# A change to a kernel

A Trainium2 kernel in raw Bass. Each change is traced through the code before it is run; then its result is given, and at the end why.

## The inputs

From the reference program:

~~~python
D_MODEL = 1024
BATCH = 1
SEQ = 512
DEPTH = 2
HEAD_DIM = 64
BLOCK = 128
A_Q_HEADS = 8
A_KV_HEADS = 2
A_GROUP = A_Q_HEADS // A_KV_HEADS
A_WINDOW = 128
B_HEADS = 8
C_HEADS = 16
C_PATTERNS = ((128, 1), (512, 4), (2048, 16))
MEM_LEN = 256
X_HEADS = 4
X_HEAD_DIM = D_MODEL // X_HEADS
D_FF = 2816
RMS_EPS = 1e-6
A_Q_W = A_Q_HEADS * HEAD_DIM
A_KV_W = A_KV_HEADS * HEAD_DIM
B_W = B_HEADS * HEAD_DIM
EVEN_IN = A_Q_W + 2 * A_KV_W + 3 * B_W
EVEN_MIX = A_Q_W + B_W
ODD_IN = 3 * C_HEADS * HEAD_DIM
ODD_MIX = C_HEADS * HEAD_DIM
DEPTH_2 = 1
D_RNN = 1024
N_RNN_BLOCKS = 16
RNN_BLOCK = D_RNN // N_RNN_BLOCKS
CONV_WIDTH = 4
LRU_C = 8.0
N_HEADS = 16
N_KV_HEADS = 4
ROT_DIM = HEAD_DIM // 4
ROPE_THETA = 500000.0
N_IDX_HEADS = 8
IDX_DIM = 64
IDX_ROT_DIM = IDX_DIM // 4
TOPK_MAX = 256
Q_BLOCK = 128
D_FF_2 = -(-8 * D_MODEL // (3 * 256)) * 256
EPS = 1e-6
D_IN = sum(IN_SPLITS)
_drawn_inputs = setup_inputs
def setup_inputs(seed=0):
    out = dict(first_inputs(seed))
    for name, value in second_inputs(seed + 1).items():
        if name != "x":
            out[name + "_2"] = value
    return out
def setup_inputs(seed=0):
    import zlib
    import numpy as np
    out = dict(_drawn_inputs(seed))
    spreads = {}
    factors = {'ev_q_gain': 6.151,
     'ev_k_gain': 6.383,
     'od_q_gain': 5.528,
     'od_k_gain': 5.283,
     'xa_norm': 6.424,
     'xa_mem_norm': 4.963,
     'xa_q_gain': 6.896,
     'xa_k_gain': 6.875,
     'ffn2_norm': 2.851,
     'rg_b_a_2': 64.0,
     'rg_b_x_2': 64.0,
     'idx_k_ln_b_2': 31.0,
     'norm_mix_pre_2': 4.854,
     'conv_b_2': 3.711,
     'idx_k_ln_g_2': 8.0,
     'norm_mix_post_2': 8.0,
     'norm_ffn_pre_2': 6.181,
     'norm_ffn_post_2': 8.0}
    for name, (base, spread) in spreads.items():
        noise = np.random.default_rng([zlib.crc32(name.encode()), seed]).standard_normal(out[name].shape)
        drawn = base * np.exp(spread * noise) if base else spread * noise
        out[name] = __import__('jax').numpy.asarray(drawn.astype(out[name].dtype))
    for name, factor in factors.items():
        out[name] = (out[name] * factor).astype(out[name].dtype)
    return out
~~~

## The kernel

This version passes the check below. Parts that the changes do not touch are left out, as marked.

~~~python
from contextlib import ExitStack
import numpy as np
import concourse.bass as bass
from concourse import mybir
F32 = mybir.dt.float32
F32R = mybir.dt.float32r
ALU = mybir.AluOpType
AF = mybir.ActivationFunctionType
AX = mybir.AxisListType.X
P = 128
S = 512
NT = S // P
D = 1024
KD = D // P
FF = 2816
KF = FF // P
# ... lines 17 to 21 left out
NRAW = 4
NW = 4
AHEAD = 3
class Flag:
# ... lines 26 to 28 left out
    def sem(self, who):
        if who not in self.sems:
            self.sems[who] = self.new(f"{self.name}_{who}")
        return self.sems[who]
class Made:
    def __init__(self, engine, ins):
        self.engine, self.ins, self.place = engine, ins, None
    def then_inc(self, flag, key, by=1):
        e = self.engine
        sem = flag.sem(e.name)
        e.count[sem] = e.count.get(sem, 0) + by
        e.steps += 1
        self.place = (sem, e.count[sem], e.name if by == 1 else None, e.steps)
        if self.ins is not None:
            self.ins.then_inc(sem, by)
        return self.also(flag, key)
# ... lines 45 to 48 left out
class Engine:
# ... lines 50 to 52 left out
    def wait_ge(self, flag, key):
        if self.e is None:
            return
        sem, value, who, place = flag.at[key]
        if who is not None:
            if self.seen.get(who, 0) >= place:
                return
            self.seen[who] = place
        else:
            if self.seen.get(sem, 0) >= value:
                return
            self.seen[sem] = value
        self.e.wait_ge(sem, value)
# ... lines 66 to 72 left out
    def activation(self, *a, **k):
        return self.made(lambda e: e.activation(*a, **k))
# ... lines 75 to 94 left out
    def max(self, *a, **k):
        return self.made(lambda e: e.max(*a, **k))
# ... lines 97 to 102 left out
    def dma_start(self, *a, **k):
        return Made(self, None if self.e is None else self.e.dma_start(*a, **k))
# ... lines 105 to 137 left out
def gemm_table(T):
    def gate_up(name, wg, wu):
        return (name, KD, [[(wg, c, 256, "h", "A"), (wu, c, 256, "h", "A")] for c in range(0, FF, 256)])
    def rows(name, w, K, widths, a="h", form="B", c0=0):
        groups = []
# ... lines 143 to 147 left out
    for l in range(2):
# ... lines 149 to 164 left out
        G.append(rows(f"f2d{l}", T["ffn2_w_down"][l], KF, [512, 512], "f", "A"))
    w = T["w_in_2"][0]
    G.append(rows("idx", w, KD, [292] * 2, c0=3584))
    G.append(rows("qkv", w, KD, [512] * 3, c0=2048))
    G.append(("rnn", KD, [[(w, c, 256, "h", "A"), (w, 1024 + c, 256, "h", "A")] for c in range(0, 1024, 256)]))
    G.append(("ya", KD, [[seg] for c in range(0, 1024, 512)
                         for seg in ((w, 4168 + c, 512, "h", "A"), (T["w_rnn_out_2"][0], c, 512, "y", "A"))]))
    G.append(rows("gb", w, KD, [512] * 2, form="A", c0=5192))
    G.append(rows("yb", T["w_att_out_2"][0], KD, [512] * 2, form="A"))
    G.append(rows("wo", T["w_o_2"][0], KD, [512] * 2, "y", "A"))
    G.append(gate_up("f3u", T["w_ffn_gate_2"][0], T["w_ffn_up_2"][0]))
    G.append(rows("f3d", T["w_ffn_down_2"][0], KF, [512, 512], "f"))
# ... lines 177 to 185 left out
CAUSAL, CAUSAL_W = widths(lambda i: (0, i + 1), NT)
# ... lines 187 to 190 left out
def program(nc, T, out):
# ... lines 192 to 196 left out
    def flag(name):
        return Flag(lambda n: ctx.enter_context(nc.semaphore(n)), name)
    bank = [ctx.enter_context(nc.psum_tensor(f"ps{i}", [P, 512], F32)) for i in range(8)]
    xT = sb("xT", [P, KD, S])
    h_at = nc.sbuf_base
    hTh = sb("hTh", [P, KD, S], F32R)
    hTl = sb("hTl", [P, KD, S], F32R)
    raw = [sb(f"raw{i}", [P, 2, 512]) for i in range(NRAW)]
    wh = [sb(f"wh{i}", [P, 2, 512], F32R) for i in range(NW)]
    wl = [sb(f"wl{i}", [P, 2, 512], F32R) for i in range(NW)]
# ... lines 207 to 209 left out
    half = sb("half", [P, 8])
# ... lines 211 to 220 left out
        return rc[:, 4 + t:5 + t]
    base = in_step(nc.sbuf_base)
    def par(name):
        o, w = PRM[name]
        return prm[:, o:o + w]
    def mis(name):
        o, w = MISC[name]
        return misc[:, o:o + w]
    ident = mis("ident")
    def hT(key):
        return Act(hTh, hTl, S, ("h", key))
    raw_in = [flag(f"raw_in{i}") for i in range(NRAW)]
# ... lines 233 to 238 stand in the diff
    ones_in = flag("ones_in")
    squared, rated, scaled, turned = flag("squared"), flag("rated"), flag("scaled"), flag("turned")
    stat_gone, xn_gone = flag("stat_gone"), flag("xn_gone")
    gated, gate_gone, prod = flag("gated"), flag("gate_gone"), flag("prod")
    put, tmp_gone = flag("put"), flag("tmp_gone")
    step, ended = flag("step"), flag("ended")
    scored, maxed, expd, masked, normed, valued = (flag(n) for n in ("scored", "maxed", "expd", "masked", "normed", "valued"))
    opened, ones_set = flag("opened"), flag("ones_set")
    table_in, gain_in = flag("table_in"), flag("gain_in")
    mem_in = [[flag(f"mem_in{l}{t}") for t in range(2)] for l in range(2)]
    bias_in = [flag(f"bias_in{i}") for i in range(4)]
    y_out = flag("y_out")
    GEMMS = gemm_table(T)
    spec = {g[0]: g for g in GEMMS}
    first, home, stream = {}, {}, []
    side_ = 0
    for name, K, groups in GEMMS:
        first[name] = len(stream)
        for g, segs in enumerate(groups):
            if g or name not in BESIDE.values():
# ... lines 259 to 264 stand in the diff
    def blocks_of(name, g):
        _, K, groups = spec[name]
        got = [[kp] for kp in range(K // 2)]
        if g == len(groups) - 1 and name not in BESIDE:
            got[-2:] = [[K // 2 - 2, K // 2 - 1]]
        return got
    def chunk(n):
        return sum(s[2] for s in stream[n][0])
    def handover(e, key):
        leave(e, key)
        if e.name != "pe":
            enter(e, key)
    def leave(e, key):
# ... lines 278 to 283 left out
    def first_weights(e, kk):
        (segs, _), o = stream[0], 0
        for w, c, width, _, _ in segs:
            e.dma_start(raw[0][:, kk, o:o + width], w[kk * P:(kk + 1) * P, c:c + width]).then_inc(
                raw_in[0], 0 if kk else "half", 16)
            o += width
    def act_loads(act):
        first_weights(act, 0)
        act.dma_start(ident, T["misc"][:, 0:P]).then_inc(ident_in, 0, 16)
        act.dma_start(prm[:, 0:8], T["prm"][:, 0:8]).then_inc(prm_in, "first gain", 16)
    def sp_weights(sp):
        sp.dma_start(x_rows[:, :, 0:256], x_in_rows[:, :, 0:256]).then_inc(x_in[0], 0, 16)
        first_weights(sp, 1)
        sp.dma_start(x_rows[:, :, 256:512], x_in_rows[:, :, 256:512]).then_inc(x_in[1], 0, 16)
        sp.wait_ge(x_in[0], 0)
        for n, (segs, kp) in enumerate(stream):
            if not n:
                continue
            if n == 2:
                sp.dma_start(prm[:, 8:], T["prm"][:, 8:]).then_inc(prm_in, 0, 16)
                sp.dma_start(x_rows[:, :, 512:], x_in_rows[:, :, 512:]).then_inc(x_in[2], 0, 16)
            elif n == 3:
                sp.dma_start(misc[:, P:], T["misc"][:, P:]).then_inc(const_in, 0, 16)
# ... lines 307 to 313 stand in the diff
                o += width
    def act_first(act, kk):
        key = 0 if kk else "half"
        act.wait_ge(raw_in[0], key)
        act.activation(wh[0][:, kk, 0:chunk(0)], raw[0][:, kk, 0:chunk(0)], AF.Copy).then_inc(w_hi, key)
        act.split = 1
    def dve_first(dve, kk):
        key = 0 if kk else "half"
        dve.wait_ge(raw_in[0], key)
        dve.wait_ge(w_hi, key)
        dve.tensor_tensor(wl[0][:, kk, 0:chunk(0)], raw[0][:, kk, 0:chunk(0)], wh[0][:, kk, 0:chunk(0)].bitcast(F32),
                          ALU.subtract).then_inc(w_lo, key)
        dve.split = 1
    def act_split(act, upto):
        while act.split <= min(upto, len(stream) - 1):
            n = act.split
            W = chunk(n)
            act.wait_ge(raw_in[n % NRAW], n)
# ... lines 332 to 341 stand in the diff
            if n >= NW:
                dve.wait_ge(w_used, n - NW)
# ... lines 344 to 349 stand in the diff
    def pe_products(pe, name, acts, side=lambda g, kp: None):
        _, K, groups = spec[name]
        n = first[name]
        for g, segs in enumerate(groups):
            jobs, o = [], 0
            for _, _, width, a, form in segs:
                A = acts[a]
                if form == "A":
                    jobs += [(A, "A", slice(o + j * P, o + (j + 1) * P), slice(0, A.n)) for j in range(width // P)]
                else:
                    jobs += [(A, "B", slice(o, o + width), slice(t * P, (t + 1) * P)) for t in range(A.n // P)]
# ... lines 361 to 367 stand in the diff
                if not g and len(block) == 1:
                    order = [(k, j, qs) for k in ks for qs in ([range(3)] if k[0] == K - 1 else [range(2), range(2, 3)])
                             for j in range(len(jobs))]
                for (k, m, kk), j, qs in order:
                    A, form, wc, tc = jobs[j]
                    b = home[name, g] + j
                    if m == 0 and kk:
                        pe.wait_ge(w_lo, 0)
                    if 0 in qs:
                        pe.wait_ge(hi_done, (A.key, k, 0))
                    if k == 0 and 0 in qs:
                        if b in pe.held:
                            pe.wait_ge(drained, pe.held[b])
                        pe.held[b] = (name, g, j)
                    Wh, Wl = wh[m % NW][:, kk, wc], wl[m % NW][:, kk, wc]
                    Ah, Al = A.hi[:, k, tc], A.lo[:, k, tc]
                    M = (wc.stop - wc.start) if form == "B" else A.n
                    full, used = k == K - 1, kk == 1 and j == len(jobs) - 1
                    parts = ((Wh, Ah), (Wl, Ah), (Wh, Al)) if form == "A" else ((Ah, Wh), (Ah, Wl), (Al, Wh))
                    for q in qs:
# ... lines 388 to 390 left out
                        ins = pe.matmul(bank[b][:, 0:M], p0, p1, start=k == 0 and q == 0, stop=k == K - 1 and q == 2)
# ... lines 392 to 402 left out
    def act_gemm(act, name, evict, side=lambda g, kp: None):
        n = first[name]
# ... lines 405 to 412 left out
    def dve_gemm(dve, name, evict, side=lambda g, kp: None):
        n = first[name]
# ... lines 415 to 429 left out
    def none(*_):
        pass
    def pool_rstd(pool, src, dst, scale, key):
        pool.tensor_scalar(dst, src, scale, EPS, ALU.mult, ALU.add).then_inc(step, ("rstd", key))
        pool.wait_ge(half_set, 0)
        pool.wait_ge(step, ("rstd", key))
        return pool.tensor_tensor(dst, dst, half[:, 0:dst.shape[1]], ALU.pow).then_inc(rated, key)
    def act_hi(act, src, A, k, cols, gone, scale=None):
        if gone is not None:
            act.wait_ge(w_used, last_chunk(gone))
        if scale is None:
            ins = act.activation(A.hi[:, k, cols], src, AF.Copy)
        else:
            ins = act.activation(A.hi[:, k, cols], src, AF.Copy, scale=scale)
        return ins.then_inc(hi_done, (A.key, k, cols.start))
    def dve_lo(dve, src, A, k, cols, scale=None):
        dve.wait_ge(hi_done, (A.key, k, cols.start))
        hi = A.hi[:, k, cols].bitcast(F32)
        if scale is None:
            ins = dve.tensor_tensor(A.lo[:, k, cols], src, hi, ALU.subtract)
        else:
            ins = dve.scalar_tensor_tensor(A.lo[:, k, cols], src, scale, hi, ALU.mult, ALU.subtract)
        return ins.then_inc(lo_done, (A.key, k))
    stat_order = ["f1u0", "mem0", "mem1", "f3d"]
    stat_before = dict(zip(stat_order[1:], stat_order))
    norm_gain = {"f1u0": par("ffn1_norm0"), "in0": par("mix_norm0"), "f2u0": par("ffn2_norm0"), "f1u1": par("ffn1_norm1"),
                 "in1": par("mix_norm1"), "f2u1": par("ffn2_norm1"), "idx": par("norm_mix_pre"), "f3u": par("norm_ffn_pre"),
                 "xa0": par("xa_norm0"), "xa1": par("xa_norm1")}
    h_before = {"in0": "f1u0", "f1u1": "f2u0", "in1": "f1u1", "idx": "f2u1", "f3u": "yb"}
    no_spread = ("xa0", "xa1", "in1")
    def rate_bank(N):
        return 4 - home[N, 0] + 3
    def act_square(act, N, src, c):
        act.wait_ge(x_ready, (src, c))
        if c >= 2:
            act.wait_ge(step, (N, "sum", max(c - 2, 1)))
        else:
            xn_wait(act, N, 0)
        act.activation(sq[c % 2], xT[:, c, :], AF.Square).then_inc(squared, (N, c))
    def act_upper(act, N, src, c, gone):
        act.wait_ge(x_ready, (src, c))
        act.wait_ge(w_used, gone)
# ... lines 472 to 480 stand in the diff
            ins = pool.tensor_tensor(total, sq[0] if c == 1 else total, sq[c % 2], ALU.add).then_inc(step, (N, "sum", c))
        if upto == KD:
            ins.also(xn_gone, (N, 0))
    def pe_sums(pe, N, b, parts, gone=()):
        if b in pe.held:
            pe.wait_ge(drained, pe.held[b])
        pe.held[b] = ("sums", N)
        pe.wait_ge(ones_in, 0)
        for t in range(NT):
            for n, (part, flag_, key) in enumerate(parts):
                pe.wait_ge(flag_, key)
                ins = pe.matmul(bank[b][:, t:t + 1], part[:, t * P:(t + 1) * P], ones[:, 0:1], start=n == 0,
# ... lines 493 to 496 left out
    def dve_means(dve, N, b):
        dve.wait_ge(summed, ("sums", N))
        dve.tensor_scalar(rc[:, 0:4], bank[b][:, 0:4], 1.0 / D, EPS, ALU.mult, ALU.add).then_inc(step, (N, "mean")).also(
            drained, ("sums", N))
    def pool_power(pool, N):
        pool.wait_ge(half_set, 0)
        pool.wait_ge(step, (N, "mean"))
        pool.tensor_tensor(rc[:, 4:8], rc[:, 0:4], half[:, 0:4], ALU.pow).then_inc(rated, N)
# ... lines 505 to 516 left out
    def pe_rates(pe, N, g, kp):
        if (g, kp) == (0, 2) and N not in ("f1u0", "f3u"):
            pe_sums(pe, N, rate_bank(N), [(total, step, (N, "sum", KD - 1))], (1,))
# ... lines 520 to 526 left out
    def act_rates(act, N, g, kp, R):
        if (g, kp) == (0, 3):
            act.wait_ge(summed, ("R", N))
            act.activation(R[:, :], bank[rate_bank(N)][:, :], AF.Copy).then_inc(put, ("R", N)).also(drained, ("R", N))
# ... lines 531 to 533 left out
    def pe_warm(pe, b, count):
        pe.wait_ge(ones_in, 0)
        for _ in range(count):
# ... lines 537 to 552 left out
        for i, _ in enumerate(pe_products(pe, "f1u0", {"h": hT("f1u0")}, side), 1):
# ... lines 554 to 558 left out
    def act_start(act):
        def upper(c):
            act.wait_ge(turned, ("x", c))
            act.wait_ge(prm_in, "first gain")
# ... lines 563 to 586 left out
        for c in range(4, KD):
            act.wait_ge(lo_done, (hT("f1u0").key, c))
            act.activation(xT[:, c, :], bank[x_bank(c)][:, :], AF.Copy).then_inc(x_ready, ("x", c)).also(drained, ("x", c))
    def dve_start(dve):
# ... lines 591 to 609 left out
        dve.tensor_scalar(rc[:, 0:4], stat[:, 0:4], 1.0 / D, EPS, ALU.mult, ALU.add).then_inc(step, ("f1u0", "mean")).also(
# ... lines 611 to 618 left out
    def xn_wait(e, user, b):
        if user in xn_before:
            e.wait_ge(xn_gone, (xn_before[user], b % 2))
    def dve_add(dve, name, scale, N=None):
        def evict(g):
            lower = N is not None and (g or N in h_before)
            for j in range(4):
# ... lines 626 to 628 left out
                dve.scalar_tensor_tensor(xT[:, c, :], bank[home[name, g] + j][:, :], scale, xT[:, c, :], ALU.mult,
                                         ALU.add).then_inc(x_ready, (name, c)).also(drained, (name, g, j))
# ... lines 631 to 658 left out
    def act_heads(act, name, g, tmp, nt, nh, hd, width, gone, N=None):
# ... lines 660 to 662 left out
        for t in range(nt):
# ... lines 664 to 667 left out
            scale = 1.0 if N is None else rate(t)
            act.activation(tmp[:, t, 0:width], b[:, 0:width], AF.Copy, scale=scale).then_inc(put, (name, g, t))
            if t >= 2:
                act.wait_ge(step, (name, g, "sum", t - 2))
            else:
                xn_wait(act, user, t)
            act.activation(xn[t % 2][:, 0:nh * hd], b[:, 0:nh * hd], AF.Square, scale=scale).then_inc(squared, (name, g, t)).also(
                drained, (name, g, t))
    def dve_head_sums(dve, name, g, ss, nt, nh, hd, behind=lambda t: None):
        for t in range(nt):
            dve.wait_ge(squared, (name, g, t))
            dve.tensor_reduce(ss[:, t, 0:nh], xn[t % 2][:, 0:nh * hd].rearrange("p (h d) -> p h d", h=nh), AX,
                              ALU.add).then_inc(step, (name, g, "sum", t)).also(xn_gone, (f"{name}:{g}", t % 2))
            dve.wait_ge(step, (name, g, "sum", t))
            dve.tensor_scalar(ss[:, t, 0:nh], ss[:, t, 0:nh], 1.0 / hd, EPS, ALU.mult, ALU.add).then_inc(
                step, (name, g, "mean", t))
            behind(t)
    def pool_head_rates(pool, name, g, ss, nt, nh, hd):
        pool.wait_ge(half_set, 0)
        for t in range(nt):
            pool.wait_ge(step, (name, g, "mean", t))
            pool.tensor_tensor(ss[:, t, 0:nh], ss[:, t, 0:nh], half[:, 0:nh], ALU.pow).then_inc(rated, (name, g, t))
# ... lines 690 to 725 left out
    def put_turned(e, dst_of, src, spans, group, done):
        at = 0
        for i in group:
            k0, k1, _, W = spans[i]
# ... lines 730 to 735 left out
        def __init__(self, H, tiles, groups, qT, kT, qkey, kkey, kv_of, V, vkeys, out, bias=None, sink=None):
# ... lines 737 to 741 left out
    class Stage:
# ... lines 743 to 772 left out
        def scores(self, g, n, u):
            A, at = self.seq[g][0], 0
            for i in A.groups[n]:
                W = A.spans[i][3]
# ... lines 777 to 788 left out
        def keep(self, g, u, i, skip=0):
            _, _, o, W = CAUSAL[i]
            return self.q[(2 * g + u) % 4][:, o + i + skip:o + i + skip + W]
        def slot_wait(self, e, g, u):
            if g >= 2:
                e.wait_ge(turned, (self.tag, g - 2, len(self.seq[g - 2][0].groups) - 1, u))
    def pe_stage(pe, T_, before, after, hand):
# ... lines 796 to 805 left out
        def scores(g, n):
# ... lines 807 to 817 left out
            for both in zip(T_.scores(g, n, 0), T_.scores(g, n, 1)):
                for u, (i, W, dst) in enumerate(both):
                    k0, k1, _, _ = A.spans[i]
# ... lines 821 to 824 left out
        def turn(g, u, part):
            A, _ = T_.seq[g]
# ... lines 827 to 860 left out
        for _ in range(96 * T_.last):
# ... lines 862 to 891 left out
        for _ in after:
            pass
    def act_stage(act, T_, evict):
# ... lines 895 to 907 left out
        def sigmoids(g, n):
# ... lines 909 to 911 left out
            for u in range(2):
# ... lines 913 to 917 left out
                for i, W, src in T_.scores(g, n, u):
                    act.activation(T_.keep(g, u, i), src, AF.Sigmoid, scale=-1.0).then_inc(expd, (tag, g, u, i)).also(
                        drained, (tag, g, "s", n, u))
        def copies(g, u, part):
            A, _ = T_.seq[g]
# ... lines 923 to 928 left out
        def upper(g):
            A, s = T_.seq[g]
            act.wait_ge(valued, (tag, g))
            act.wait_ge(w_used, first[T_.next] - 4 + (A.base + s) // 2)
# ... lines 933 to 959 left out
    def pool_stage(pool, T_):
        tag = T_.tag
        for g, (A, _) in enumerate(T_.seq):
            if A.stick:
                for group in A.groups:
                    for u in range(2):
                        for i in group:
                            W = A.spans[i][3]
# ... lines 968 to 973 left out
    def dve_stage(dve, T_, evict):
# ... lines 975 to 994 left out
        def divide(g, u):
            A, _ = T_.seq[g]
            den, es, rd = (T_.small(g, u, k) for k in range(2, 5))
            dve.wait_ge(expd, (tag, g, u))
            if A.sink is not None:
                dve.tensor_tensor(den, den, es, ALU.add).then_inc(step, (tag, g, u, "d"))
# ... lines 1001 to 1007 left out
        def breaks(g, u):
            A, _ = T_.seq[g]
            for group in A.groups:
                for i in group:
                    W = A.spans[i][3]
                    rev = T_.keep(g, u, i)[:, ::-1]
                    dve.wait_ge(masked, (tag, g, u, i))
                    dve.tensor_tensor_scan(rev, rev, T_.zero[:, 0:1].to_broadcast([P, W]), 1.0, ALU.mult,
                                           ALU.add).then_inc(step, (tag, g, u, i))
# ... lines 1017 to 1041 left out
    class Whole:
        groups = [[0, 1], [2, 3]]
# ... lines 1044 to 1084 left out
    def whole_turned(e, A, h, n):
# ... lines 1086 to 1088 left out
        put_turned(e, A.pt[h % 2], bank[A.tv + n], WHOLE, A.groups[n], (A.tag, h, n)).also(drained, (A.tag, h, "t", n))
# ... lines 1090 to 1107 left out
    def dve_whole(dve, A, finish, then):
        for s in range(A.H + 3):
# ... lines 1110 to 1119 left out
            if s < A.H:
# ... lines 1121 to 1131 left out
                dve.tensor_scalar(nm, mx, -A.scale, None, ALU.mult).then_inc(maxed, (A.tag, s))
# ... lines 1133 to 1194 left out
    def act_mix(act, g):
        for j in range(4):
# ... lines 1197 to 1200 left out
            else:
                xn_wait(act, "wo", 0)
# ... lines 1203 to 1226 left out
    def dve_mix(dve, g):
# ... lines 1228 to 1234 left out
        if g:
            b = home["wo", 1]
            dve.wait_ge(summed, ("most sums", "wo"))
            dve.tensor_scalar(rc[:, 0:4], bank[home["f3u", 0] + 1][:, 0:4], 1.0 / D, EPS, ALU.mult, ALU.add).then_inc(
# ... lines 1239 to 1241 left out
            dve.scalar_tensor_tensor(rc[:, 0:4], bank[b][:, 0:4], 1.0 / D, rc[:, 0:4], ALU.mult, ALU.add).then_inc(
                step, ("wo", "mean")).also(drained, ("sums", "wo"))
            dve.wait_ge(rated, "wo")
            dve_split(dve, first["f3u"] + 2)
            dve.wait_ge(summed, ("R", "wo"))
            for c in range(KD):
                if c == 4:
                    dve_split(dve, first["f3u"] + 3)
                dve.wait_ge(step, ("mix", c))
                ins = dve.tensor_tensor(GB[:, c, :], GB[:, c, :], bank[b][:, :], ALU.mult).then_inc(step, ("mixed", c))
                if c == KD - 1:
# ... lines 1253 to 1255 left out
                dve.tensor_tensor(xT[:, c, :], xT[:, c, :], GB[:, c, :], ALU.add).then_inc(x_ready, ("wo", c))
# ... lines 1257 to 1259 left out
            dve_lower(dve, "f3u", KD - 1)
    x_back = sb("x_back", [P, NT, D], F32, Area(h_at))
    post_gain = sb("post_gain", [P, D], F32, Area(h_at + 16384))
    def back_bank(u):
        return 4 - home["f3d", 0] + u
# ... lines 1265 to 1275 left out
    def act_back(act, g, kp):
        if g == 0 and kp in (1, 2, 4, 5):
            t = (1, 2, 4, 5).index(kp)
            act.wait_ge(w_used, last_chunk("f3u"))
            for u in range(2):
                act.wait_ge(turned, ("back", t, u))
                act.activation(x_back[:, t, 512 * u:512 * u + 512], bank[back_bank(2 * (t % 2) + u)][:, :], AF.Copy).then_inc(
                    put, ("back", t)).also(drained, ("back", t, u))
    y0 = [xn[t // 2][:, 512 * (t % 2):512 * (t % 2) + 512] for t in range(NT)]
    y1 = [ffns["f3"].sg[i][:, :] for i in range(2)]
    sq3 = [ffns["f3"].pr[i][:, :] for i in range(2)]
    def act_post(act, g):
        act.wait_ge(w_used, last_chunk("f3u"))
        for t in range(NT):
            act.wait_ge(summed, ("f3d", g, t))
            act.wait_ge(stat_gone, stat_before["f3d"])
            if t >= 2:
                act.wait_ge(squared, ("f3d", g, t - 2))
            elif g:
                act.wait_ge(squared, ("f3d", 0, t + 2))
            else:
# ... lines 1297 to 1305 stand in the diff
            pool.wait_ge(step, ("f3d", "mean", t))
            pool.tensor_tensor(r, r, half[:, 0:1], ALU.pow).then_inc(rated, ("f3d", t))
    def dve_post(dve, g):
        dve.wait_ge(gain_in, 0)
        xn_wait(dve, "f3d", 0)
        xn_wait(dve, "f3d", 1)
        for t in range(NT):
            r, part = stat[:, 8 + t:9 + t], stat[:, 4 * g + t:4 * g + t + 1]
            dve.wait_ge(squared, ("f3d", g, t))
            if not g:
                dve.tensor_scalar(r, part, 1.0 / D, EPS, ALU.mult, ALU.add).then_inc(step, ("f3d", "part", t))
                dve.tensor_tensor(y0[t], bank[home["f3d", 0] + t][:, :], post_gain[:, 0:512], ALU.mult).then_inc(
                    step, ("f3d", "y0", t))
                continue
            dve.wait_ge(step, ("f3d", "part", t))
            dve.scalar_tensor_tensor(r, part, 1.0 / D, r, ALU.mult, ALU.add).then_inc(step, ("f3d", "mean", t))
            if t >= 2:
                dve.wait_ge(x_ready, ("f3d", t - 2, 1))
            dve.tensor_tensor(y1[t % 2], bank[home["f3d", 1] + t][:, :], post_gain[:, 512:], ALU.mult).then_inc(
                step, ("f3d", "y1", t))
            dve.wait_ge(rated, ("f3d", t))
            dve.wait_ge(put, ("back", t))
            for u, y in enumerate((y0[t], y1[t % 2])):
                dve.wait_ge(step, ("f3d", f"y{u}", t))
                at = x_back[:, t, 512 * u:512 * u + 512]
                dve.scalar_tensor_tensor(at, y, r, at, ALU.mult, ALU.add).then_inc(x_ready, ("f3d", t, u))
    def pool_recurrence(pool):
# ... lines 1333 to 1335 left out
        pool.tensor_scalar(la[:, 2, :], la[:, 0, :], 2.0, None, ALU.add).then_inc(step, "la 2+e")
# ... lines 1337 to 1341 left out
        for n in range(17, 0, -2):
# ... lines 1343 to 1346 left out
            pool.tensor_scalar(la[:, 4, :], la[:, 4, :], 1.0 / n, None, ALU.add).then_inc(step, ("la sum", n))
# ... lines 1348 to 1353 left out
        pool.tensor_tensor(coef[:, :], la[:, 4, :], la[:, 1, :], ALU.add).then_inc(step, "coef")
# ... lines 1355 to 1361 left out
    def act_recurrence(act):
        act.wait_ge(step, "la abs")
        act.activation(la[:, 0, :], la[:, 0, :], AF.Exp, scale=-1.0).then_inc(step, "la exp")
# ... lines 1365 to 1403 left out
    def act_in0(act):
# ... lines 1405 to 1412 left out
        def evict(g):
# ... lines 1414 to 1417 left out
            elif g == 2:
                for t in range(1, NT, 2):
                    act.wait_ge(summed, ("in0", g, t))
                    act.activation(e_vb[:, t, :], bank[home["in0", g] + t][:, :], AF.Copy, scale=rate(t)).then_inc(
# ... lines 1422 to 1508 left out
    def act_in1(act):
# ... lines 1510 to 1514 left out
        def evict(g):
# ... lines 1516 to 1518 left out
            for t in range(1, NT, 2):
                act.wait_ge(summed, ("in1", g, t))
                act.activation(o_v[:, t, 512 * (g - 4):512 * (g - 3)], bank[home["in1", g] + t][:, :], AF.Copy,
                               scale=rate(t)).then_inc(
# ... lines 1523 to 1659 left out
    def act_kv(act, C):
# ... lines 1661 to 1666 left out
        def evict(g):
# ... lines 1668 to 1672 left out
            act.activation(C.v[:, 1, 512 * g:512 * (g + 1)], bank[home[C.kv, g] + 1][:, :], AF.Copy).then_inc(
# ... lines 1674 to 1839 left out
    def act_idx(act):
        handover(act, "sparse")
        def evict(g):
            for t in range(NT):
                b = bank[home["idx", g] + t]
                act.wait_ge(summed, ("idx", g, t))
                act.wait_ge(rated, "idx")
                if g == 0:
                    act.activation(tq[:, t, 0:292], b[:, 0:292], AF.Copy, scale=rate(t)).then_inc(drained, ("idx", g, t))
                else:
                    act.activation(ti[:, t, 0:72], b[:, 220:292], AF.Copy, scale=rate(t)).then_inc(put, ("idx", 1, t))
                    act.activation(tq[:, t, 292:512], b[:, 0:220], AF.Copy, scale=rate(t)).then_inc(
                        put, ("idx", 0, t)).also(drained, ("idx", g, t))
# ... lines 1853 to 1856 left out
    def dve_idx_stats(dve):
        for t in range(NT):
            dve.wait_ge(put, ("idx", 1, t))
# ... lines 1860 to 1862 left out
    def dve_idx_norm(dve):
        for t in range(NT):
# ... lines 1865 to 1871 left out
            dve.tensor_tensor(k, k, lng[:, 1, :], ALU.add).then_inc(step, ("ik bias", t))
    def pool_idx(pool):
# ... lines 1874 to 1877 left out
        for t in range(NT):
            pool_rope(pool, tq[:, t, :], t, 8, ("idx", 0, t), [(put, ("idx", 0, t))]).then_inc(scaled, ("idx", 0, t))
        for t in range(NT):
            pool.wait_ge(put, ("idx", 1, t))
# ... lines 1882 to 1885 left out
        for t in range(NT):
# ... lines 1887 to 1890 left out
            pool.tensor_copy(ti[:, t, 64:128], k).then_inc(scaled, ("idx", 1, t))
# ... lines 1892 to 1898 left out
    def dve_again(dve, ks):
        for k in ks:
            dve.wait_ge(put, ("R", "idx"))
# ... lines 1902 to 1920 left out
    def act_qkv(act):
# ... lines 1922 to 1930 left out
        def evict(g):
            for t in range(NT):
# ... lines 1933 to 1935 left out
                act.activation(qkv_buf[g][:, t, :], bank[home["qkv", g] + t][:, :], AF.Copy, scale=rate(t)).then_inc(
# ... lines 1937 to 1970 left out
    def tile_of(i, s):
        _, _, o, W = CAUSAL[i]
        return s[:, o:o + W]
    def pe_scores(pe):
        pe_turn(pe, "qkv", 2, tq, 4, NT)
        n = 0
        for h in range(8):
            r = slice(64 * (h % 2), 64 * (h % 2) + 64)
            for i in range(1, NT):
# ... lines 1980 to 1982 left out
                pe.wait_ge(put, ("idx", 0, "T", h // 2))
                pe.wait_ge(put, ("idx", 1, "T", 0))
# ... lines 1985 to 1988 left out
    def act_scores(act):
        act_turned(act, "qkv", 2, 4, NT, qkv_dst(2), None)
        n = 0
        for h in range(8):
            for i in range(1, NT):
                W = CAUSAL[i][3]
# ... lines 1995 to 1997 left out
                else:
                    xn_wait(act, "ix", n // 2)
# ... lines 2000 to 2003 left out
    def dve_scores(dve):
        dve_turned(dve, "qkv", 2, 4, NT, qkv_dst(2), None)
        n = 0
        for h in range(8):
            for i in range(1, NT):
                W = CAUSAL[i][3]
# ... lines 2010 to 2027 left out
        for _ in range(count):
# ... lines 2029 to 2082 left out
    def act_decay(act, g):
        for j in range(2):
# ... lines 2085 to 2087 left out
            act.activation(th[:, j, :], ra[:, j, :], AF.Tanh, scale=coef[:, c:c + 1]).then_inc(step, ("tanh", g, j))
        for j in range(2):
            c = 2 * g + j
            act.wait_ge(step, ("tanh", g, j))
            act.activation(ra[:, j, :], ra[:, j, :], AF.Exp, scale=ncoef[:, c:c + 1]).then_inc(step, ("decay", g, j))
# ... lines 2093 to 2100 left out
    def dve_decay(dve, g):
        for j in range(2):
            dve.wait_ge(step, ("aa", g, j))
            dve.scalar_tensor_tensor(th[:, j, :], ri[:, j, :], 1.0, th[:, j, :], ALU.add, ALU.mult).then_inc(
                step, ("1-aa", g, j))
    def dve_scan(dve, g, j):
# ... lines 2107 to 2111 left out
        dve.tensor_tensor_scan(ri[:, j, :], ra[:, j, :], th[:, j, :], 0.0, ALU.mult, ALU.add).then_inc(step, ("scan", g, j))
# ... lines 2113 to 2156 left out
    def act_rnn(act):
# ... lines 2158 to 2162 left out
        def evict(g):
            for j in range(2):
# ... lines 2165 to 2168 left out
                elif g == 0:
                    xn_wait(act, "xc", 0)
                o = PRM["conv_w"][0] + 24 + c
                act.activation(xc[g % 2][:, j, :], bank[home["rnn", g] + j][:, :], AF.Identity, bias=par("conv_b")[:, c:c + 1],
                               scale=prm[:, o:o + 1]).then_inc(step, ("conv", g, j, 0))
# ... lines 2174 to 2178 left out
    def dve_rnn(dve):
# ... lines 2180 to 2185 left out
        def evict(g):
            for j in range(2):
                x_ = bank[home["rnn", g] + j]
                for k in range(1, 4):
# ... lines 2190 to 2192 left out
                    ins = dve.scalar_tensor_tensor(at, x_[:, 0:S - k], prm[:, o:o + 1], at, ALU.mult, ALU.add).then_inc(
# ... lines 2194 to 2214 left out
    def act_ya(act):
# ... lines 2216 to 2222 left out
        def evict(g):
            if g == 1:
                handover(act, "mg")
            if g % 2 == 0:
                for j in range(4):
# ... lines 2228 to 2230 left out
                    else:
                        xn_wait(act, "ya:1", j // 2)
# ... lines 2233 to 2268 left out
    def act_gb(act):
        def evict(g):
            for c in range(g, 4, 1 + g):
                act.wait_ge(summed, ("gb", g, c))
                if g:
                    act.activation(GB[:, 4 + c, :], bank[home["gb", g] + c][:, :], AF.Copy).then_inc(
# ... lines 2275 to 2307 left out
    def dve_yb(dve):
# ... lines 2309 to 2312 left out
        def evict(g):
            for c in range(4):
# ... lines 2315 to 2320 left out
                dve.tensor_tensor(GB[:, k, :], GB[:, k, :], Mg[:, k, :], ALU.add).then_inc(step, ("z", k))
# ... lines 2322 to 2324 left out
    def pe_program(pe):
        pe.held = {}
        for l, C in enumerate(crosses):
            f1, f2 = ffns[f"f1{l}"], ffns[f"f2{l}"]
# ... lines 2329 to 2341 left out
            pe_gemm(pe, f2.up, {"h": hT(f2.up)}, rates_side(pe_rates, pe, f2.up))
            pe_gemm(pe, f2.down, {"f": f2.F})
        handover(pe, "sparse")
        pe_gemm(pe, "idx", {"h": hT("idx")}, rates_side(pe_rates, pe, "idx"))
# ... lines 2346 to 2353 left out
        for i, _ in enumerate(pe_products(pe, "f3u", {"h": hT("f3u")}, side), 1):
            if i == 86:
                pe_sums(pe, "f3u", rate_bank("f3u"), [(total, step, ("f3u", "sum", KD - 1))], (1,))
        pe_gemm(pe, "f3d", {"f": ffns["f3"].F}, lambda g, kp: pe_back(pe, g, kp))
    def act_program(act):
        act.split = 0
        act_start(act)
        for l, C in enumerate(crosses):
            f1, f2 = ffns[f"f1{l}"], ffns[f"f2{l}"]
            act_ffn_up(act, f1)
            act_gemm(act, f1.down, act_add(act, f1.down, f"in{l}"))
# ... lines 2365 to 2372 left out
            act_gemm(act, f"xo{l}", act_add(act, f"xo{l}", f2.up), act_late(act, f"xo{l}", f2.up))
            act_ffn_up(act, f2)
            act_gemm(act, f2.down, act_add(act, f2.down, "idx" if l else "f1u1"))
# ... lines 2376 to 2383 left out
        act_gemm(act, "f3d", lambda g: act_post(act, g), lambda g, kp: act_back(act, g, kp))
    def dve_program(dve):
        dve.split, dve.chosen, dve.x_last = 0, 0, ["x"] * KD
        dve_start(dve)
        for l, C in enumerate(crosses):
            f1, f2 = ffns[f"f1{l}"], ffns[f"f2{l}"]
            dve_ffn_up(dve, f1)
            dve_gemm(dve, f1.down, dve_add(dve, f1.down, 0.5, f"in{l}"))
# ... lines 2392 to 2399 left out
            dve_xq(dve, C)
            dve_cross(dve, C)
            dve_gemm(dve, f"xo{l}", dve_add(dve, f"xo{l}", 1.0, f2.up), dve_late(dve, f"xo{l}", f2.up))
            dve_ffn_up(dve, f2)
            dve_gemm(dve, f2.down, dve_add(dve, f2.down, 0.5, "idx" if l else "f1u1"))
        dve_idx(dve)
        dve_qkv(dve)
        dve_rnn(dve)
        dve_ya(dve)
        dve_stage(dve, SX, dve_gb(dve))
        dve_yb(dve)
        dve_gemm(dve, "wo", lambda g: dve_mix(dve, g))
# ... lines 2412 to 2418 stand in the diff
        for l, C in enumerate(crosses):
            f1, f2 = ffns[f"f1{l}"], ffns[f"f2{l}"]
            leave(pool, f1.up)
            if l:
# ... lines 2423 to 2429 stand in the diff
            pool_kv(pool, C)
            pool_xq(pool, C)
# ... lines 2432 to 2438 stand in the diff
        pool_ya(pool)
        handover(pool, "yb")
        pool_mix(pool)
# ... lines 2442 to 2447 stand in the diff
        for t in range(NT):
            for u in range(2):
                c = slice(512 * u, 512 * u + 512)
                sp.wait_ge(x_ready, ("f3d", t, u))
                sp.dma_start(out[0, t * P:(t + 1) * P, c], x_back[:, t, c]).then_inc(y_out, (t, u), 16)
        sp.wait_ge(y_out, (NT - 1, 1))
    programs = (("sp", sp_program), ("pe", pe_program), ("act", act_program), ("dve", dve_program), ("pool", pool_program))
    for name, write in programs:
        write(Engine(name, None))
    with nc.Block() as block:
        block.sync(lambda e: sp_program(Engine("sp", e)))
        block.tensor(lambda e: pe_program(Engine("pe", e)))
# ... lines 2460 to 2510 left out
def kernel(**inputs):
# ... lines 2512 to 2515 left out
    for name, a in lay_out(inputs).items():
        arrays[f"in_{name}"] = a
        T[name] = nc.dram_tensor(f"in_{name}", a.shape, mybir.dt.from_np(a.dtype), kind="ExternalInput").ap()
# ... lines 2519 to 2522 left out
~~~

## The check

Each version is built for the chip and then run in the instruction-level simulator with its race detector on. The run must end, and the outputs must be finite and agree with the reference within bounds. A version can fail by a data race, a semaphore race, a deadlock, NaN or inf, wrong values, a read of memory that it has not written, or a refusal by the build. The simulator fills memory that was never written with NaN and refuses most reads of bytes that still belong to an earlier tile. The race detector takes semaphore waits and drains, with what follows from them, as order. Queue order serves between TensorE's matmuls and transposes, except in the row-tile case below; on another engine it does not order a compute instruction's write after an earlier compute instruction's read, whatever the distance. It also counts as data races, when nothing orders them, two engines on one PSUM bank and 32-partition quadrant, reads included; two matmuls from different row tiles of one tiling mode into one bank and quadrant; and two Pool instructions in which different Q7 cores both read or both write the same 16 partitions, the cores being counted from each operand's start partition. A wait on an engine's compute instruction covers its earlier compute instructions. Most reads of SBUF or PSUM bytes last written under another tensor's name are refused, padding included.

## Change 1, to the kernel above

~~~diff
--- before.py
+++ after.py
@@ -233,6 +233,8 @@
     x_in = [flag(f"x_in{t}") for t in range(3)]
     ident_in, prm_in, const_in, half_set = flag("ident_in"), flag("prm_in"), flag("const_in"), flag("half_set")
     w_hi, w_lo, w_used = flag("w_hi"), flag("w_lo"), flag("w_used")
+    w_neg = flag("w_neg")
+    w_sum = [flag(f"w_sum{i}") for i in range(NW)]
     summed, drained = flag("summed"), flag("drained")
     hi_done, lo_done = flag("hi_done"), flag("lo_done")
     x_ready = flag("x_ready")
@@ -259,6 +261,12 @@
                 side_ ^= 1
             home[name, g] = 4 * side_
             stream += [(segs, kp) for kp in range(K // 2)]
+    by_sum = {n for name, K, groups in GEMMS if K == KF for n in range(first[name], first[name] + len(groups) * K // 2)}
+    def lower_ready(e, n):
+        if n in by_sum:
+            e.wait_ge(w_sum[n % NW], n)
+        else:
+            e.wait_ge(w_lo, n if n else "half")
     def last_chunk(name):
         _, K, groups = spec[name]
         return first[name] + len(groups) * K // 2 - 1
@@ -307,7 +315,7 @@
             r, o = n % NRAW, 0
             if n >= NRAW:
                 sp.wait_ge(w_hi, n - NRAW)
-                sp.wait_ge(w_lo, n - NRAW)
+                sp.wait_ge(w_neg if n - NRAW in by_sum else w_lo, n - NRAW)
             for w, c, width, _, _ in segs:
                 sp.dma_start(raw[r][:, :, o:o + width], w[kp * 256:(kp + 1) * 256, c:c + width].rearrange(
                     "(c p) n -> p c n", p=P)).then_inc(raw_in[r], n, 16)
@@ -332,10 +340,15 @@
             if n >= NW:
                 act.wait_ge(w_used, n - NW)
             act.activation(wh[n % NW][:, :, 0:W], raw[n % NRAW][:, :, 0:W], AF.Copy).then_inc(w_hi, n)
+            if n in by_sum:
+                act.activation(wl[n % NW][:, :, 0:W], raw[n % NRAW][:, :, 0:W], AF.Copy, scale=-1.0).then_inc(w_neg, n)
             act.split += 1
     def dve_split(dve, upto):
         while dve.split <= min(upto, len(stream) - 1):
             n = dve.split
+            if n in by_sum:
+                dve.split += 1
+                continue
             W = chunk(n)
             dve.wait_ge(raw_in[n % NRAW], n)
             dve.wait_ge(w_hi, n)
@@ -344,6 +357,14 @@
             dve.tensor_tensor(wl[n % NW][:, :, 0:W], raw[n % NRAW][:, :, 0:W], wh[n % NW][:, :, 0:W].bitcast(F32),
                               ALU.subtract).then_inc(w_lo, n)
             dve.split += 1
+    def pool_split(pool, name, upto):
+        for n in range(max(first[name], pool.split), first[name] + upto):
+            segs, kp = stream[n]
+            w, c, W, _, _ = segs[0]
+            pool.wait_ge(w_neg, n)
+            pool.dma_start(wl[n % NW][:, :, 0:W], w[kp * 256:(kp + 1) * 256, c:c + W].rearrange(
+                "(c p) n -> p c n", p=P).bitcast(F32R), accum_op=ALU.add).then_inc(w_sum[n % NW], n, 16)
+            pool.split = n + 1
     def pe_gemm(pe, name, acts, side=lambda g, kp: None):
         for _ in pe_products(pe, name, acts, side):
             pass
@@ -361,7 +382,7 @@
                 o += width
             for block in blocks_of(name, g):
                 for u in range(len(block)):
-                    pe.wait_ge(w_lo, n + u if n else "half")
+                    lower_ready(pe, n + u)
                 ks = [(2 * kp + kk, n + kp - block[0], kk) for kp in block for kk in range(2)]
                 order = [(k, j, range(3)) for k in ks for j in range(len(jobs))] if len(block) == 1 else \
                         [(k, j, range(3)) for j in range(len(jobs)) for k in ks]
@@ -472,9 +493,10 @@
         act_hi(act, xT[:, c, :], hT(N), c, slice(0, S), None, norm_gain[N][:, c:c + 1])
     def dve_lower(dve, N, c):
         dve_lo(dve, xT[:, c, :], hT(N), c, slice(0, S), norm_gain[N][:, c:c + 1])
-    def pool_sums(pool, N, upto=KD):
-        xn_wait(pool, N, 1)
-        for c in range(1, upto):
+    def pool_sums(pool, N, upto=KD, since=1):
+        if since == 1:
+            xn_wait(pool, N, 1)
+        for c in range(since, upto):
             pool.wait_ge(squared, (N, c))
             if c >= 2:
                 pool.wait_ge(step, (N, "sum", c - 1))
@@ -1297,9 +1319,10 @@
                 act.wait_ge(lo_done, (ffns["f3"].F.key, KF - 2 + t))
             act.activation(sq3[t % 2], bank[home["f3d", g] + t][:, :], AF.Square,
                            accum_out=stat[:, 4 * g + t:4 * g + t + 1]).then_inc(squared, ("f3d", g, t))
-    def pool_post(pool):
+    def pool_gain(pool):
         pool.wait_ge(w_used, last_chunk("f3u"))
         pool.dma_start(post_gain[:, :], T["norm_ffn_post_2"].partition_broadcast(P)).then_inc(gain_in, 0, 16)
+    def pool_post(pool):
         pool.wait_ge(half_set, 0)
         for t in range(NT):
             r = stat[:, 8 + t:9 + t]
@@ -2412,7 +2435,7 @@
         dve_ffn_up(dve, ffns["f3"])
         dve_gemm(dve, "f3d", lambda g: dve_post(dve, g))
     def pool_program(pool):
-        pool.chosen, pool.ropes = 0, 0
+        pool.chosen, pool.ropes, pool.split = 0, 0, 0
         pool.memset(ones[:, :], 1.0).then_inc(ones_in, 0)
         pool.memset(half[:, :], -0.5).then_inc(half_set, 0)
         pool_start(pool)
@@ -2423,7 +2446,10 @@
                 pool_rates(pool, f1.up)
             else:
                 pool_recurrence(pool)
-            pool_sums(pool, f"in{l}")
+            pool_split(pool, f1.down, 14)
+            pool_sums(pool, f"in{l}", 4)
+            pool_split(pool, f1.down, 22)
+            pool_sums(pool, f"in{l}", since=4)
             (pool_in1 if l else pool_in0)(pool)
             (pool_odd if l else pool_even)(pool)
             pool_out(pool, C)
@@ -2432,7 +2458,10 @@
             pool_sums(pool, f2.up)
             leave(pool, f2.up)
             pool_rates(pool, f2.up)
-            pool_sums(pool, "idx" if l else "f1u1")
+            pool_split(pool, f2.down, 14)
+            pool_sums(pool, "idx" if l else "f1u1", 4)
+            pool_split(pool, f2.down, 22)
+            pool_sums(pool, "idx" if l else "f1u1", since=4)
         pool_idx(pool)
         pool_qkv(pool)
         pool_rnn(pool)
@@ -2442,6 +2471,9 @@
         leave(pool, "f3u")
         pool_sums(pool, "f3u")
         pool_rates(pool, "f3u")
+        pool_split(pool, "f3d", 4)
+        pool_gain(pool)
+        pool_split(pool, "f3d", 22)
         pool_post(pool)
     def sp_program(sp):
         sp_weights(sp)
~~~

### Trace

1. Hunks in order.
 - New flags: `w_neg`, and `w_sum[0..3]`, one per `wl` slot.
 - `by_sum` and `lower_ready`: choose the flag PE waits on for a chunk.
 - `sp_weights`: the reuse wait on `raw` becomes `w_neg` for by_sum chunks.
 - `act_split`: a second activation writes `wl[n % NW]` with `scale=-1.0`.
 - `dve_split`: skips by_sum chunks.
 - `pool_split`: new, an accumulating DMA from DRAM into `wl`.
 - `pe_products`: calls `lower_ready`.
 - `pool_sums`: gains `since`.
 - `pool_post`: the gain load moves to `pool_gain`.
 - `pool_program`: sets `pool.split`, and places splits around the sums of both down products per layer and of f3d.

2. Index set. `K == KF` is 22, and the printed rows are f2d and f3d with `[512, 512]`; the f1d row is among the left-out lines. Then `len(groups) * K // 2` = 2*22//2 = 22 chunks, 11 per group. `pool_split` runs to 14 and then 22, and for f3d to 4 and then 22. `max(first[name], pool.split)` resumes at first+14. Nothing is skipped or doubled. `segs[0]` is the only segment of a group, so W = 512 = `chunk(n)`.

3. Arithmetic. `wh` = raw rounded to F32R. The new activation writes -raw into an F32R tile, which rounds to -wh if rounding is symmetric in sign. The DMA adds w, giving w - wh, the same low part the DVE subtraction gave. Could the source be rounded before the add, leaving zero? The Trainium skill's DMA page says a float32r source is read as float32, and that a float32r destination always casts. So the addend is the full value.

4. Operand legality. Accumulate and cast both belong to SWDGE, and `pool.dma_start` issues there. Destination `[128, 2, 512]` steps partitions in dim 0 only, source runs are 2 KiB, and no destination element repeats. The Trainium skill does not say that a cast and an accumulate may be combined, nor does it forbid it; this remains a build risk. The activation reads SBUF and writes SBUF with an immediate scale, which is legal.

5. Slot `wl[n % 4]`, first trip with first = F. ACT waits `w_used, F - 4`, writes wh and then wl, and increments `w_neg`. Pool waits `w_neg, F` and issues the DMA (+16). PE waits `w_sum[F % 4]` at key F. Is PE's read of `wh` still ordered? `w_neg` follows `w_hi` on ACT, and a wait on an engine's compute instruction covers its earlier compute instructions, so yes. ACT's write at F+4 waits `w_used, F`, which follows PE's `w_sum` wait. The accumulate therefore never meets another access of these bytes.

6. Semaphores of the DMAs. DMA n+4 on `w_sum[n % 4]` needs w_neg(n+4), thus w_used(n), thus PE's wait for the full 16 of DMA n. Two increments never overlap on one semaphore. Five flags have one incrementing engine each, so five semaphores are added; the total cannot be formed.

7. `raw` reuse. The SP load of n waits `w_hi, n - 4` and `w_neg, n - 4`. Both ACT reads of raw are covered, and DVE no longer reads it. For a non-by_sum predecessor, `w_lo` stays. The key exists in each branch. In `pe_products` the extra `pe.wait_ge(w_lo, 0)` concerns chunk 0, which is not by_sum.

8. Removed DVE waits. Did DVE's later writes rest on its skipped `w_used` waits? `dve_lo` waits `hi_done`, and ACT's `act_upper` has waited `w_used, gone` before that, so hTl is covered. After a down product, DVE's next ordinary split waits `w_used, n - NW`, whose PE signal follows the `w_sum` wait. Ordered.

9. Deadlock, first half. Pool issues chunks 0..13 and then does `pool_sums(..., 4)`. In evict(0), ACT's square c=2 waits `(N, "sum", 1)`, which needs Pool past w_neg 13. Has ACT split 13 before evict(0)? Group 0 ends at chunk 10, and 10 + AHEAD = 13. The body of `act_gemm` is left out. `dve_mix` calling `dve_split(dve, first["f3u"] + 2)` in wo's last eviction fits a look-ahead counted from a block's first chunk: the merged block starts at last-1, which reaches first+1, and the call adds one. For the unmerged group 0 that gives 13. Stopping at 12 would deadlock; the printed clues point to 13, without proving it.

10. Deadlock, second half. Pool waits `squared (N, 3)` before issuing chunk 14, and PE needs w_sum 14 to finish group 1. So squares 0..3 must come at evict(0). `lower = N is not None and (g or N in h_before)` shows DVE handling group 0's new h at once for in0, f1u1, in1 and idx, all in `h_before`. The squares in `act_add` are left out. If they follow x_ready per group, square 3 needs only sum 1, and Pool moves on to 14..21.

11. Group 1. ACT reaches w_neg 21 before evict(1), since w_used 17 suffices and the last merged block starts at 20. Pool leaves the split and resumes at c=4, waiting sum 3, which its own earlier call made. ACT's squares 4 and 5 need sums 2 and 3, present already; square 6 needs sum 4, which follows. `xn_gone` is signalled once, at `upto == KD`, and `xn_wait` is skipped only in the second half.

12. `pool_recurrence` precedes the first split. Could it wait on an ACT exp placed after f1d? Pool already had it before `pool_sums(in0)`, whose sums ACT's squares need. If those squares sit in f1d's evictions, as step 10 supposes, the exp must come before them. The exact call place is left out.

13. f3d. Pool issues 0..3; chunk 3 needs w_used of f3u's last chunk, the same condition as in `pool_gain`. The gain DMA then goes out with its wait kept, and chunks 4..21 follow. `dve_post(0)` waits `gain_in`, which needs no later chunk. `pool_post` follows w_neg 21, and its `rated` is needed only at DVE's evict(1). ACT's evict(0) waits on nothing new from Pool. No cycle.

14. Dry run. `Engine(name, None)` returns from waits early and records places. `pool.split` is set at the start of each run, so both runs issue the same sequence.

15. Weighing. No race appears. What remains is the look-ahead and square placement in left-out lines (deadlock), then the accumulate into F32R (build or values). The counts 14 and 4 match AHEAD exactly. The riskiest new access is the accumulating DMA into `wl`, closed by `pool.wait_ge(w_neg, n)` before it and `e.wait_ge(w_sum[n % NW], n)` after it. The forecast is a pass, with deadlock the main alternative.

Verdict before the run: it passes the check (chance of passing: 70 in 100).

### Result

The version passed the check. It also gave the right result on a Trainium2 chip.

## Why change 1 passed

A near version failed with a data race:

~~~text
RaceCondition: Single-core race (core 0)
READ(wh0) without proper synchronization with prior op WRITE(wh0) which is Activation instruction #110, but this READ is only synchronized with Activation instructions through #109.
Prior Instruction I-17502 : ACT Activation out=[dt.float32r@wh0_set:[[1024, 128], [1, 1024]]] in=[dt.float32@raw0_set:[[1024, 128], [1, 1024]], 0, 1, 0] func=ActivationFunctionType.Copy  update:S[w_hi_act]++1
[cut]
~~~

From that version to this one:

~~~diff
--- before.py
+++ after.py
@@ -340,7 +340,7 @@
             if n >= NW:
                 act.wait_ge(w_used, n - NW)
+            act.activation(wh[n % NW][:, :, 0:W], raw[n % NRAW][:, :, 0:W], AF.Copy).then_inc(w_hi, n)
             if n in by_sum:
                 act.activation(wl[n % NW][:, :, 0:W], raw[n % NRAW][:, :, 0:W], AF.Copy, scale=-1.0).then_inc(w_neg, n)
-            act.activation(wh[n % NW][:, :, 0:W], raw[n % NRAW][:, :, 0:W], AF.Copy).then_inc(w_hi, n)
             act.split += 1
     def dve_split(dve, upto):
~~~

For chunks in `by_sum`, PE no longer waits on `w_lo`. Through `lower_ready` it waits only `e.wait_ge(w_sum[n % NW], n)`, yet its matmuls read both `wl` and `wh`. The accumulating DMA writes only `wl`, so the order for `wh` must come through Pool's `pool.wait_ge(w_neg, n)`.

The code issues the `wh` activation with `.then_inc(w_hi, n)` first, then the `wl` activation with `.then_inc(w_neg, n)`. The check's statement that a wait on an engine's compute instruction covers its earlier compute instructions decides the case: `w_neg` covers the `wh` write, and `w_sum` carries that to PE.

The near version swaps these two lines. Its message fits exactly: the `wh0` write is Activation instruction #110, updating `w_hi_act`, while the read is ordered only through #109, likely the `wl` activation that raises `w_neg`. The reader is not named in the cut message; a PE matmul on `wh0` is likely.

For chunks outside `by_sum`, `w_lo` protects this, because `dve_split` waits `w_hi` before its subtraction.

On `wl` itself, `w_neg` orders ACT's write before the DMA, and the full 16 on `w_sum` orders the DMA before PE. ACT's next write waits `w_used, n - NW`.

The trace in hindsight. The forecast was right. Step 5 decided it: "`w_neg` follows `w_hi` on ACT" is the very order that the near version reverses. Step 1 misdescribes f3d: its two splits stand around `pool_gain(pool)`, not around sums, as step 13 has it. No step that bears on the outcome is false. The result settles the doubt in step 4 over cast with accumulate into F32R, for the build, and for the chip by its own correct run. It also settles steps 9, 10 and 12: no deadlock arises from the look-ahead or from the placement of the squares and the exp. Those three rested on left-out lines; step 9 inferred the reach of 13 from 10 + AHEAD. Step 3 took sign-symmetric rounding as a condition; the correct values agree with it. Stopping the look-ahead at 12 was not run.

To carry over. When a consumer's wait is replaced by one on a later DMA that writes only one of its operands, check that the flag the DMA waits on comes after the writes of every other operand on the producing engine.
